# A change to a kernel

A Trainium2 kernel in raw Bass. Each change is traced through the code before it is run; then its result is given, and at the end why.

## The inputs

From the reference program:

~~~python
D_MODEL = 1024
BATCH = 1
SEQ = 512
DEPTH = 2
D_MIX = D_MODEL
D_CONV = D_MIX // 4
D_LRU = D_MIX // 4
D_ATTN = D_MIX // 2
CONV_KERNEL = 31
LRU_HEADS = 4
LRU_HEAD_DIM = D_LRU // LRU_HEADS
LRU_CONV = 4
LRU_C = 8.0
HEAD_DIM = 64
N_Q_HEADS = D_ATTN // HEAD_DIM
N_KV_HEADS = 2
GQA_REP = N_Q_HEADS // N_KV_HEADS
KV_DIM = N_KV_HEADS * HEAD_DIM
WINDOW = 128
BLOCK = 128
REL_BUCKETS = 32
REL_MAX_DIST = 128
D_FF = 2816
ALPHA = (2.0 * DEPTH) ** 0.25
BETA = (8.0 * DEPTH) ** -0.25
LN_EPS = 1e-5
D_IN = 2 * D_CONV + 2 * D_LRU + D_ATTN + 2 * KV_DIM
DEPTH_2 = 1
CTX_LEN = 256
GRID_W = 64
CHUNK = 128
ROWS_PER_CHUNK = CHUNK // GRID_W
EPS = 1e-6
SSD_HEAD_DIM = 64
SSD_HEADS = D_MODEL // SSD_HEAD_DIM
SSD_WIDTH = SSD_HEADS * SSD_HEAD_DIM
SSD_GROUPS = 4
SSD_STATE = 128
SSD_CONV = 3
DT_MIN = 0.001
DT_MAX = 0.1
GN = SSD_GROUPS * SSD_STATE
N_XBC = SSD_WIDTH + 2 * GN
N_SCAN = N_XBC + 2 * SSD_HEADS
MLP_WIDTH = D_MODEL
MLP_GROUP_DIM = 128
N_EXPERTS = 16
def setup_inputs(seed=0):
    out = dict(first_inputs(seed))
    for name, value in second_inputs(seed + 1).items():
        if name != "x":
            out[name + "_2"] = value
    return out
def setup_inputs(seed=0):
    import zlib
    import numpy as np
    out = dict(_drawn_inputs(seed))
    spreads = {}
    factors = {'lru_bx': 8.0, 'attn_sinks': 6.59, 'c_ctx_2': 2.76, 'd_skip_2': 8.0}
    for name, (base, spread) in spreads.items():
        noise = np.random.default_rng([zlib.crc32(name.encode()), seed]).standard_normal(out[name].shape)
        drawn = base * np.exp(spread * noise) if base else spread * noise
        out[name] = __import__('jax').numpy.asarray(drawn.astype(out[name].dtype))
    for name, factor in factors.items():
        out[name] = (out[name] * factor).astype(out[name].dtype)
    return out
~~~

## The kernel

This version passes the check below. Parts that the changes do not touch are left out, as marked.

~~~python
import concourse.bass as bass
from concourse import mybir
from contextlib import ExitStack
import numpy as np
def first_block_program(nc, d, mem):
    f32 = mybir.dt.float32
    ALU, ACT, AX = mybir.AluOpType, mybir.ActivationFunctionType, mybir.AxisListType
    ALPHA = (2.0 * 2) ** 0.25
    L, KT, FT, T = 2, 8, 22, 512
    HEADS, WIN = 8, 128
    SLOTS, HT, HK = 4, T // 2, FT // 2
    ctx = ExitStack()
    with ctx:
        arena, psum, scratch = mem["arena"], mem["psum"], mem["scratch"]
        cursor = [0]
        def place(*shape):
            size = int(np.prod(shape))
            v = arena[:, cursor[0]:cursor[0] + size]
            cursor[0] += size
            assert cursor[0] <= mem["size"], cursor[0]
            if len(shape) == 2:
                return v.rearrange("p (a b) -> p a b", b=shape[1])
            if len(shape) == 3:
                return v.rearrange("p (a b c) -> p a b c", b=shape[1], c=shape[2])
            return v
        def sem(name):
            return mem["sem"](name)
        xT = place(KT, T)
        ident = place(128)
        mod = place(49, 2)
        params2 = place(160)
        rT = place(KT, T)
        ring = [place(2048) for _ in range(SLOTS)]
        wsum_at = cursor[0]
# ... lines 35 to 42 left out
        lam_y, lam_z, lam_q, lam_s = place(L, 2), place(L, 2), place(L, 2), place(L, 2)
        sinks = place(L * HEADS)
        gate_w = place(4, 128)
        band = place(HEADS, 2 * WIN)
        acc = place(T)
# ... lines 48 to 58 stand in the diff
        blocks = [place(5, HT) for _ in range(2)]
        end = cursor[0]
        cursor[0] = hid_at
# ... lines 62 to 66 left out
        r_gate, i_gate, decay, mult = (place(2, T) for _ in range(4))
# ... lines 68 to 73 left out
        cursor[0] = max(cursor[0], end)
# ... lines 75 to 88 left out
        def w_blocks(slot, n):
            return ring[slot][:, 0:n * 512].rearrange("p (d k f c) -> p d k f c", d=2, f=2, c=128)
# ... lines 91 to 96 left out
            return cur[:, c:c + 1]
        x_in, rows_in, more_rows, oh_in, sink_in, e_out, band_in = map(sem, (
# ... lines 99 to 106 stand in the diff
        unit_done, x_ready, silu_done = sem("unit_done"), sem("x_ready"), sem("silu_done")
        sums_ready, xs_ready, hid_ready, first_ready, r_ready = map(sem, (
            "sums_ready", "xs_ready", "hid_ready", "first_ready", "r_ready"))
        cur_ready = sem("cur_ready")
        acc_ready, centre_done, diff_ready, sq_ready, delta_done, delta_sq, var_done, small_var, std_ready = map(
            sem, ("acc_ready", "centre_done", "diff_ready", "sq_ready", "delta_done", "delta_sq",
                  "var_done", "small_var", "std_ready"))
        rstd_small, rstd_done, norm_ready = map(sem, ("rstd_small", "rstd_done", "norm_ready"))
        gw_ready, gw_used, xc_ready, gate_mm, gates_ready, decay_ready, m2_ready, mult_ready = map(
            sem, ("gw_ready", "gw_used", "xc_ready", "gate_mm", "gates_ready", "decay_ready",
                  "m2_ready", "mult_ready"))
        conv_ready, cmean_done, cdiff, csq, cvar_done, cstd, cnorm, y_act, y_dve = map(sem, (
            "conv_ready", "cmean_done", "cdiff", "csq", "cvar_done", "cstd", "cnorm", "y_act",
            "y_dve"))
        s_done, s_used, max_ready, exp_ready, prob_ready, tr_done, pt_ready, o_done, o_used = map(
            sem, ("s_done", "s_used", "max_ready", "exp_ready", "prob_ready", "tr_done",
                  "pt_ready", "o_done", "o_used"))
        UP, OUT = HK, 14
# ... lines 125 to 134 left out
        def landed(g):
            return 16 * sum(loads_of(h) for h in range(g % SLOTS, g + 1, SLOTS))
        NORM_ORDER = (0, 4, 1, 5, 2, 6, 3, 7)
        NORM_AT = (0, 4, 0, 4, 4, 0)
        def set_at(f, m):
            return 4 * ((m + (f == 2)) % 2)
# ... lines 141 to 145 left out
        def _(sp):
            sp.dma_start(x_tok, d["x"][0].rearrange("(t p) n -> p t n", p=128)).then_inc(x_in, 16)
# ... lines 148 to 155 stand in the diff
                to = w_blocks(slot, 4).rearrange("p d k f c -> p (d k) f c")
                for half in range(2):
                    cols = bass.ds((i + half * UP) * 128, 128)
                    sp.dma_start(to[:, :, half, :], tiles(d[name][l, s, :, cols])).then_inc(w_ready[slot], 16)
            def first_loads():
# ... lines 161 to 173 stand in the diff
                    first_loads()
                else:
                    pair(0, at, at, True)
                    pair(1, at + 2, at + 2, True)
                with sp.Fori(1, UP // 2) as i:
                    for p in range(2):
                        pair(i * 2 + p, i * 4 + (at + 2 * p), at + 2 * p, True)
                if f == 0:
                    sp.wait_ge(e_out, 16)
                    sp.dma_start(band, bass.AP(scratch.tensor, scratch.offset + WIN - 1,
# ... lines 184 to 190 stand in the diff
                    sp.wait_ge(unit_done, g - SLOTS + 1)
                    to = w_blocks(g % SLOTS, n).rearrange("p d k f c -> p d k (f c)")
                    for half in range(2):
                        r = (half * HK + k0) * 128
# ... lines 195 to 200 stand in the diff
                    sp.wait_ge(gw_used, l)
                sp.wait_ge(consts, 1)
# ... lines 203 to 207 left out
                for n, (kind, t) in enumerate(MIX):
                    g = mix_at(l) + n
                    slot = g % SLOTS
                    sp.wait_ge(unit_done, g - SLOTS + 1)
                    to = ring[slot][:, 0:KT * 128].rearrange("p (k c) -> p k c", c=128)
                    if kind == "q":
                        for h in range(2):
                            c = 1024 + 64 * (t + 4 * h)
                            sp.dma_start(to[:, :, 64 * h:64 * h + 64], tiles(d["w_in"][l, :, c:c + 64]))\
                              .then_inc(w_ready[slot], 16)
                    else:
                        c = COLS[kind] + 128 * t
                        for h in range(2):
                            sp.dma_start(to[:, 4 * h:4 * h + 4, :],
                                         tiles(d["w_in"][l, 512 * h:512 * h + 512, c:c + 128]))\
                              .then_inc(w_ready[slot], 16)
                for i in range(KT):
                    g = mix_at(l) + OUT + i
                    slot = g % SLOTS
                    sp.wait_ge(unit_done, g - SLOTS + 1)
                    to = ring[slot][:, 0:KT * 128].rearrange("p (k c) -> p k c", c=128)
                    cols = slice(i * 128, i * 128 + 128)
                    sp.dma_start(to[:, 0:4, :], tiles(d["w_out"][l, 0:512, cols])).then_inc(w_ready[slot], 16)
                    for h in range(2):
                        src = d["w_out"][l, 512 + 256 * h:768 + 256 * h, cols]
                        sp.dma_start(to[64 * h:64 * h + 64, 4:8, :],
                                     src.rearrange("(j p) c -> p j c", p=64)).then_inc(w_ready[slot], 16)
                ffn_loads(2 * l + 1)
        @block.gpsimd
        def _(pool):
            pool.memset(gate_w, 0.0)
            pool.memset(onesD, 1.0 / 1024)
            pool.memset(ones256, 1.0 / 256)
            pool.memset(ones768, 1.0 / 768)
# ... lines 242 to 249 stand in the diff
                pool.memset(row_of[32 * g:32 * g + 1, g, :], 1.0)
            pool.drain()
            pool.affine_select(out=ident, in_=ident, compare_op=ALU.not_equal, fill=1.0, base=0,
                               pattern=[[-1, 128]], channel_multiplier=1)
            pool.drain()
            pool.sem_inc(consts, 1)
# ... lines 256 to 271 left out
            for name, n in (("c_2", 8), ("c_ctx_2", 8), ("ada_b_2", 48), ("norm1_w_2", 8), ("norm2_w_2", 8),
                            ("conv_b_2", 16), ("ssd_norm_w_2", 8), ("final_norm_w_2", 8)):
                v = d[name] if len(d[name].shape) == 1 else d[name][0]
                pool.dma_start(rows[at:at + n, 4, :], v.rearrange("(k p) -> k p", p=128)).then_inc(more_rows, 16)
# ... lines 276 to 291 stand in the diff
                        pool.wait_ge(bank_free[0], l * 11 + 7 + i + 1)
                        pool.wait_ge(bank_free[1], l * 11 + 7 + i + 1)
# ... lines 294 to 297 left out
                    else:
                        for k in (2 * i, 2 * i + 1):
                            pool.drain()
                            last = pool.tensor_tensor(acc, acc, rT[:, k, :], ALU.add)
# ... lines 302 to 310 stand in the diff
            pe.sem_inc(set_free[0], 1)
            pe.wait_ge(consts, 1)
            pe.wait_ge(x_in, 16)
            for j, k in enumerate(NORM_ORDER):
                if j >= 2:
                    pe.wait_ge(x_ready, j - 1)
                for t in range(4):
                    mm = pe.transpose(bank(6 + j % 2)[:, t * 128:(t + 1) * 128],
                                      x_tok[:, t, k * 128:(k + 1) * 128], ident)
# ... lines 320 to 322 left out
            for l in range(L):
                pe.transpose(psum[:, 4, l * 132:l * 132 + 70], rows[0:70, 2 * l, :], ident[0:70, 0:70])
                mm = pe.transpose(psum[:, 4, l * 132 + 70:l * 132 + 132], rows[0:62, 2 * l + 1, :],
                                  ident[0:62, 0:62])
            pe.transpose(psum[:, 4, 264:376], rows[0:112, 4, :], ident[0:112, 0:112])
            mm = pe.transpose(psum[:, 4, 376:424], rows[0:48, 5, :], ident[0:48, 0:48])
# ... lines 329 to 338 left out
            def norm_stats(n):
# ... lines 340 to 361 left out
                for g in range(4):
                    mm = pe.matmul(psum[:, at + 3, g * 128:g * 128 + 128], row_of[:, g, :], rstd,
# ... lines 364 to 374 stand in the diff
                        (1, HT, wv[:, 1, k, 1, :], T4), (2, 0, sv[:, 0, k, :], T1),
                        (2, HT, wv[:, 0, k, 1, :], T3))
                for b, c, w, x in left:
# ... lines 378 to 384 stand in the diff
                    if k_waits:
                        pe.wait_ge(xs_ready, f * 4 + k + 1)
# ... lines 387 to 394 stand in the diff
                at = ffn_at(f)
                def pair(i, slot, u):
# ... lines 397 to 404 stand in the diff
                pair(UP - 1, at + 2 * UP - 2, 2 * UP - 2)
                for u in range(DOWN):
                    g = at + 2 * UP + u
                    q, (k0, n) = u // 4, PARTS[u % 4]
                    pe.wait_ge(sums_ready, f * FFN_U + 2 * UP + u + 1)
                    if u % 4 == 0:
                        pe.wait_ge(set_free[q % 2], f * 13 + UP + q // 2 + 1)
                    if u == 13:
                        norm_centre(f // 2 * 3 + f % 2 * 2)
                    wv, sv = w_blocks(g % SLOTS, n), w_sums(u % 2, n)
# ... lines 415 to 424 stand in the diff
                if n:
                    pe.wait_ge(s_used, l * 4 + n)
                if n == 2:
# ... lines 428 to 461 left out
            def mixer(l):
                def unit(n):
                    kind, _ = MIX[n]
                    side, g = n % 2, mix_at(l) + n
                    pe.wait_ge(w_ready[g % SLOTS], landed(g))
# ... lines 467 to 480 left out
                    mm.then_inc(unit_done, 1)
# ... lines 482 to 515 left out
                pe.sem_inc(gw_used, 1)
                for i in range(KT):
                    side, g = i % 2, mix_at(l) + OUT + i
                    pe.wait_ge(w_ready[g % SLOTS], landed(g))
# ... lines 520 to 529 left out
                    mm.then_inc(unit_done, 1)
# ... lines 531 to 536 left out
        def _(act):
# ... lines 538 to 556 left out
            act.wait_ge(consts, 1)
            act.activation(junk, eps_ln, ACT.Silu)
            for j, k in enumerate(NORM_ORDER):
# ... lines 560 to 567 stand in the diff
            act.dma_start(scratch, erow[0:HEADS, :].unsqueeze(1).to_broadcast([HEADS, 128, 3 * WIN]))\
               .then_inc(e_out, 16)
            act.wait_ge(consts, 1)
# ... lines 571 to 574 left out
                       .then_inc(sq_ready, 1)
            def norm(n, g):
                act.wait_ge(diff_ready, n * 4 + 4)
                for k in (6, 7):
                    act.activation(xT[:, k, :], rT[:, k, :], ACT.Square).then_inc(sq_ready, 1)
                act.wait_ge(delta_done, n * 2 + 2)
                act.activation(dsq, psum[:, NORM_AT[n] + 3, 0:128], ACT.Square).then_inc(delta_sq, 1)
                act.wait_ge(small_var, n + 1)
                act.activation(vstd, vstd, ACT.Sqrt, bias=eps_ln).then_inc(std_ready, 1)
                for j, k in enumerate(NORM_ORDER):
                    act.wait_ge(norm_ready, n * KT + j + 1)
                    act.activation(xT[:, k, :], rT[:, k, :], ACT.Identity, bias=col(LNB + g + k),
                                   scale=col(LNG + g + k)).then_inc(x_ready, 1)
            def ffn(f):
                at = ffn_at(f)
                def first_product(m, g, b0):
                    act.wait_ge(unit_done, g + 1)
                    act.copy(blocks[m][:, 4, :], psum[:, b0, 0:HT]).then_inc(first_ready, 1)
                def pair(i, g):
                    first_product(0, g, set_at(f, 0))
                    act.wait_ge(set_free[0], i + (f * 13 + 2))
                    act.activation(blocks[0][:, 0:4, :], blocks[0][:, 0:4, :], ACT.Silu).then_inc(silu_done, 1)
                    first_product(1, g + 1, set_at(f, 1))
                with act.Fori(0, UP) as i:
                    pair(i, i * 2 + at)
                n = f // 2 * 3 + f % 2 * 2
                act.activation(junk, eps_ln, ACT.Sqrt)
# ... lines 602 to 607 stand in the diff
                act.wait_ge(max_ready, l * 4 + n + 1)
                first = 0 if n else WIN
# ... lines 610 to 614 left out
            def copies(l, n):
                for r in range(4):
# ... lines 617 to 619 left out
                    act.copy(probT[:, 2 * r:2 * r + 2, first:, :], src[:, :, first:, :])\
                       .then_inc(pt_ready, 1)
                act.wait_ge(o_done, l * 4 + n + 1)
                act.copy(yT[:, 4:8, n * 128:(n + 1) * 128],
                         psum[:, n % 2, :].rearrange("p (j q) -> p j q", q=128)).then_inc(o_used, 1)
            def mixer(l):
                def put(n):
                    kind, t = MIX[n]
                    act.wait_ge(unit_done, mix_at(l) + n + 1)
# ... lines 629 to 651 left out
                for t in range(2):
                    last = act.activation(i_gate[:, t, :], bank(6 + t), ACT.Sigmoid, bias=col(BX + t))
                last.then_inc(gates_ready, 1)
                act.drain()
                for t in range(2):
                    act.activation(decay[:, t, :], r_gate[:, t, :], ACT.Exp, scale=col(C8 + t))
                    last = act.activation(mult[:, t, :], r_gate[:, t, :], ACT.Tanh, scale=col(NC8 + t))
                last.then_inc(decay_ready, 1)
# ... lines 660 to 682 left out
        def _(dve):
# ... lines 684 to 699 left out
            def norm(n, f):
# ... lines 701 to 718 left out
                for k in range(4):
# ... lines 720 to 723 left out
                        minus_delta(k + 2)
                    if f is not None and k:
# ... lines 726 to 739 stand in the diff
                    dve.wait_ge(unit_done, done)
                wv, sv = w_blocks(slot, n), w_sums(side, n)
# ... lines 742 to 748 left out
            def first_sums(f, u):
                g = ffn_at(f) + u
                sums(u, g % SLOTS, 4, landed(g), g - 1 if f == 2 else None)
            def collect(m, ready, b0):
                ps = psum[:, b0:b0 + 4, :].rearrange("p b (h t) -> p (b h) t", h=2)
                out = blocks[m]
                dve.wait_ge(first_ready, ready)
                dve.tensor_tensor(out[:, 0:5:4, :], out[:, 4:5, :].to_broadcast([128, 2, HT]), ps[:, 1:3, :],
                                  ALU.add)
                dve.drain()
                dve.tensor_tensor(out[:, 1:4:2, :], out[:, 4:5, :].to_broadcast([128, 2, HT]), ps[:, 4:6, :],
# ... lines 760 to 762 left out
                dve.tensor_tensor(out[:, 2:4, :], out[:, 3:4, :].to_broadcast([128, 2, HT]), ps[:, 3:5, :],
                                  ALU.add).then_inc(set_free[m], 1)
            def ffn(f):
                at = ffn_at(f)
                def pair(i, slot, g, loaded, last):
                    for m in range(2):
                        if last:
                            n = at + 2 * UP + m
# ... lines 771 to 781 stand in the diff
                    four = hid[:, B11:B11 + 4, h, :].rearrange("p b o t -> p b (o t)")
                    dve.tensor_tensor(four, blocks[0][:, 0:4, :], blocks[1][:, 0:4, :], ALU.mult)
# ... lines 784 to 791 left out
                with dve.Fori(0, UP // 2) as i:
# ... lines 793 to 796 left out
                pair(UP - 1, at + 2 * UP - 2, at + 2 * UP - 2, None, True)
                n = f // 2 * 3 + f % 2 * 2
                for u in range(DOWN):
                    g, q = at + 2 * UP + u, u // 4
                    if u + 2 < DOWN:
                        sums(u % 2, (g + 2) % SLOTS, PARTS[(u + 2) % 4][1], landed(g + 2), g + 1)
                    elif f == 1 and u + 2 == DOWN:
# ... lines 804 to 815 stand in the diff
                        dve.scalar_tensor_tensor(
                            out=rT[:, 2 * q:2 * q + 2, :].rearrange("p a b -> p (a b)"), in0=two,
# ... lines 818 to 820 left out
            def scores(l, n):
# ... lines 822 to 827 left out
                dve.tensor_reduce(mx[:, b, :], p, AX.X, ALU.max)
# ... lines 829 to 843 left out
            def taps(out, pad, n, w, bias):
                for c in range(n):
                    for t in range(2):
                        src = pad[:, t, c:c + T]
                        if c == 0:
                            last = dve.tensor_scalar(out[:, t, :], src, col(w + t), col(bias + t),
                                                     ALU.mult, ALU.add)
                        else:
                            last = dve.scalar_tensor_tensor(out=out[:, t, :], in0=src,
# ... lines 853 to 858 left out
            def mixer(l):
# ... lines 860 to 873 left out
                def recurrent_in(t):
                    n = 10 + t
                    dve.wait_ge(unit_done, mix_at(l) + n + 1)
# ... lines 877 to 915 left out
                for i in range(KT):
                    dve.wait_ge(unit_done, mix_at(l) + OUT + i + 1)
# ... lines 918 to 929 left out
            dve.tensor_copy(params2, psum[:, 4, 264:424]).then_inc(par2_ok, 1)
# ... lines 931 to 937 left out
            dve.sem_inc(set_free[1], 1)
# ... lines 939 to 960 left out
            dve.scalar_tensor_tensor(out=lam_s, in0=lam, scalar=0.0, in1=lam_s, op0=ALU.min,
                                     op1=ALU.subtract)
# ... lines 963 to 971 stand in the diff
                ffn(2 * l)
                mixer(l)
                ffn(2 * l + 1)
def second_mixer_program(nc, d, mem):
    f32 = mybir.dt.float32
    ALU, ACT, AX = mybir.AluOpType, mybir.ActivationFunctionType, mybir.AxisListType
    KT, T, C = 8, 512, 256
    NT, NC, CH = 4, 2, 128
# ... lines 980 to 983 left out
    with ctx:
        arena, psum = mem["arena"], mem["psum"]
        cursor = [0]
        def place(*shape):
            size = int(np.prod(shape))
            v = arena[:, cursor[0]:cursor[0] + size]
            cursor[0] += size
            assert cursor[0] <= mem["size"], cursor[0]
            if len(shape) == 2:
                return v.rearrange("p (a b) -> p a b", b=shape[1])
            if len(shape) == 3:
                return v.rearrange("p (a b c) -> p a b c", b=shape[1], c=shape[2])
            return v
        def sem(name):
            return mem["sem"]("m_" + name)
        res = place(KT, T)
        ident = place(128)
        mod = place(49, 2)[:, 1:, :]
# ... lines 1002 to 1035 left out
        before = arena[:, scan_at:scan_at + 4096]
# ... lines 1037 to 1056 left out
        HT = T // 2
# ... lines 1058 to 1081 left out
        s = {n: sem(n) for n in names}
        w_ready = [sem("w_ready0"), sem("w_ready1")]
        bank_free = [sem("bank_free0"), sem("bank_free1")]
        unit_done = s["unit_done"]
# ... lines 1086 to 1090 left out
        joint_in = [sem("joint_in0"), sem("joint_in1"), sem("joint_in2")]
# ... lines 1092 to 1095 left out
        def _(sp):
            def slot_free(pair, side):
                sp.wait_ge(unit_done, 2 * pair + side + 1)
            def tiles(w):
                return w.rearrange("(k p) c -> p k c", p=128)
# ... lines 1101 to 1120 left out
            sp.dma_start(w_dt, tiles(d["w_in_2"][0, :, 2048:2080])).then_inc(s["wdt_in"], 16)
# ... lines 1122 to 1143 left out
            def joint_load(u, name, c0):
                if u:
                    sp.wait_ge(unit_done, JOINT + u)
# ... lines 1147 to 1163 left out
        def _(pool):
# ... lines 1165 to 1171 left out
            pool.sem_inc(s["ones_ok"], 1)
# ... lines 1173 to 1175 left out
            pool.sem_inc(s["pads_ok"], 1)
# ... lines 1177 to 1189 left out
            pool.sem_inc(s["consts"], 1)
# ... lines 1191 to 1204 left out
        def _(pe):
            pe.sem_inc(unit_done, 2)
            pe.sem_inc(bank_free[0], 1)
            pe.sem_inc(bank_free[1], 1)
# ... lines 1209 to 1237 left out
            def units(pair0, n, x, width):
                with pe.Fori(0, n) as i:
                    for side in range(2):
# ... lines 1241 to 1244 left out
                        mm.then_inc(unit_done, 1)
# ... lines 1246 to 1263 left out
            def unit(m, x, ready=None):
# ... lines 1265 to 1271 left out
                mm.then_inc(unit_done, 1)
# ... lines 1273 to 1317 left out
            pe.wait_ge(s["consts"], 1)
# ... lines 1319 to 1357 left out
            def v_half(j):
# ... lines 1359 to 1373 left out
                mm.then_inc(unit_done if half else s["vh_done"], 1)
# ... lines 1375 to 1417 left out
            def joint_unit(u, x, x_sum):
                m = u % 2
                wv, sv, b0 = w_blocks(u), wsum[m], 4 * m
# ... lines 1421 to 1436 left out
                mm.then_inc(unit_done, 1)
# ... lines 1438 to 1453 left out
        def _(act):
# ... lines 1455 to 1459 left out
            def scan_units(pair0, n, pad, width, dst, tile0=0):
                act.wait_ge(s["pads_ok"], 1)
                with act.Fori(0, n) as i:
                    for side in range(2):
                        act.wait_ge(unit_done, (i + pair0) * 2 + side + 3)
                        act.copy(pad[:, side, 1:1 + width], psum[:, side, 0:width]).then_inc(bank_free[side], 1)
# ... lines 1466 to 1478 left out
            def token_copies(n, round0):
                for r in range(3 * n):
# ... lines 1481 to 1483 left out
                    act.copy(to, bank(6 + r % 2)).then_inc(s["tr_used"], 1)
# ... lines 1485 to 1515 left out
            def u_out(m, k):
                act.wait_ge(unit_done, m + 3)
# ... lines 1518 to 1520 left out
            def decay_matrices(n):
# ... lines 1522 to 1528 left out
                for way, m, ready in ((1, db, "fb_ready"), (0, df, "ff_ready")):
                    for h in range(4):
                        at = H * way + 4 * g + h
                        last = act.activation(m[:, b, h, :], m[:, b, h, :], ACT.Exp,
                                              bias=nacum[:, c, at:at + 1])
                    last.then_inc(s[ready], 1)
            decay_matrices(0)
            for n in range(NT * G):
                if n + 1 < NT * G:
                    decay_matrices(n + 1)
                if n < 8:
                    at, half = n // 2, n % 2
                    if half:
                        act.wait_ge(unit_done, VP * 2 + at + 3)
# ... lines 1543 to 1549 left out
                if n == 8:
                    act.drain()
                    act.sem_inc(s["v_gelu"], 1)
            act.wait_ge(s["ws_tr"], 1)
            for r in range(2):
                last = act.copy(ws_T[:, 4 * r:4 * r + 4, :].rearrange("p a b -> p (a b)"), bank(2 + r))
            last.then_inc(s["ws_ok"], 1)
            act.wait_ge(s["v_mean"], 1)
            for t in range(NT):
                if t:
                    act.drain()
                last = act.activation(sq_v, v_tok[:, t, :], ACT.Square, accum_out=v_var[:, t:t + 1])
# ... lines 1562 to 1567 left out
            for n in range(8):
                act.wait_ge(unit_done, ZP * 2 + n + 3)
                if n >= 2:
                    act.wait_ge(s["z_ok"], n - 1)
                act.activation(z_s[:, n % 2, :], bank(n % 2), ACT.Silu).then_inc(bank_free[n % 2], 1)
# ... lines 1573 to 1577 left out
            for u in range(20):
                act.wait_ge(unit_done, JOINT + u + 3)
                act.copy(blocks[u % 4][:, 4, :], psum[:, 4 * (u % 2), 0:HT]).then_inc(s["first_ok"], 1)
# ... lines 1581 to 1585 left out
        def _(dve):
# ... lines 1587 to 1601 left out
            dve.sem_inc(s["rootl_ok"], 1)
# ... lines 1603 to 1606 left out
            dve.sem_inc(s["zero_ok"], 1)
# ... lines 1608 to 1637 left out
            def scan_units(pair0, n, pad, width, tile0=0):
                with dve.Fori(0, n) as i:
                    for side in range(2):
# ... lines 1641 to 1644 left out
                        for c in (1, 2):
                            dve.drain()
                            last = dve.scalar_tensor_tensor(out=o, in0=pad[:, side, c:c + width], scalar=w[c],
                                                            in1=o, op0=ALU.mult, op1=ALU.add)
                        last.then_inc(s["conv_done"], 1)
# ... lines 1650 to 1670 left out
            def pass_state(k):
# ... lines 1672 to 1677 left out
                b0 = st_banks(k)[0]
# ... lines 1679 to 1685 left out
            dve.sem_inc(s["rootc_ok"], 1)
# ... lines 1687 to 1692 left out
            dve.sem_inc(s["dt_part_ok"], 1)
# ... lines 1694 to 1704 left out
            dve.wait_ge(s["consts"], 1)
# ... lines 1706 to 1723 left out
            def masked(n):
# ... lines 1725 to 1728 left out
                for m, at, mask in ((df, 2 + 3 * b, mask_f), (db, 3 + 3 * b, mask_b)):
                    last = dve.tensor_tensor(m[:, b, :, :], psum[:, at, :].rearrange("p (h i) -> p h i", i=CH),
                                             mask.unsqueeze(1).to_broadcast([128, 4, CH]), ALU.add)
                last.then_inc(s["tm_ready"], 1)
# ... lines 1733 to 1744 left out
            def skip(n):
# ... lines 1746 to 1748 left out
                for t in range(2):
                    k = 2 * g + t
                    last = dve.scalar_tensor_tensor(out=y[:, k, chunk], in0=xbc[:, k, chunk],
# ... lines 1752 to 1754 left out
                last.then_inc(s["y_used"], 1)
# ... lines 1756 to 1768 left out
            for t in range(NT):
                last = dve.tensor_scalar(v_tok[:, t, :], v_tok[:, t, :], v_sum[:, t:t + 1], None, ALU.subtract)
            last.then_inc(s["v_mean"], 1)
# ... lines 1772 to 1798 left out
            def weight_sums(u):
                side = u % 2
                dve.wait_ge(joint_in[(u + 2) % 3], u // 3 * 32 + 32)
                if u >= 2:
                    dve.wait_ge(unit_done, JOINT + u + 1)
# ... lines 1804 to 1852 left out
            for u in range(20):
# ... lines 1854 to 1870 left out
                elif u % 4 >= 2:
# ... lines 1872 to 1876 left out
                    if u % 4 == 3:
                        other = blocks[2][:, 0:4, :].rearrange("p b t -> p (b t)")
# ... lines 1879 to 1887 left out
def experts_program(nc, d, mem):
    f32 = mybir.dt.float32
    ALU, ACT, AX = mybir.AluOpType, mybir.ActivationFunctionType, mybir.AxisListType
    KT, T, NT, E, CAP, D = 8, 512, 4, 16, 64, 1024
    PAIRS, SLOTS = E // 2, 12
    ctx = ExitStack()
    with ctx:
        arena, psum = mem["arena"], mem["psum"]
        cursor = [0]
        def place(*shape):
            size = int(np.prod(shape))
            v = arena[:, cursor[0]:cursor[0] + size]
            cursor[0] += size
            assert cursor[0] <= mem["size"], cursor[0]
            if len(shape) == 2:
                return v.rearrange("p (a b) -> p a b", b=shape[1])
            if len(shape) == 3:
                return v.rearrange("p (a b c) -> p a b c", b=shape[1], c=shape[2])
            return v
        res = place(KT, T)
        ident = place(128)
        mod = place(49, 2)[:, 1:, :]
# ... lines 1910 to 1947 left out
        s = {n: mem["sem"]("e_" + n) for n in (
# ... lines 1949 to 1953 left out
        w_ready = [mem["sem"](f"e_w_ready{i}") for i in range(SLOTS)]
        block = ctx.enter_context(nc.Block())
        @block.sync
        def _(sp):
# ... lines 1958 to 1963 left out
            with sp.Fori(0, PAIRS) as q:
                for u in range(3 * KT):
# ... lines 1966 to 1968 left out
                    sp.dma_start(ring[u % SLOTS], src.rearrange("e p c -> p e c"))\
                      .then_inc(w_ready[u % SLOTS], 16)
# ... lines 1971 to 1975 left out
        def _(pool):
# ... lines 1977 to 1981 left out
            pool.sem_inc(s["consts"], 1)
        @block.tensor
        def _(pe):
            pe.sem_inc(s["unit_used"], SLOTS)
            pe.sem_inc(s["y_free"], 1)
# ... lines 1987 to 2103 left out
        def _(act):
# ... lines 2105 to 2130 left out
            def gathered():
                for k in range(4):
                    last = act.activation(xg[:, k, :], psum[:, 4, k * 128:(k + 1) * 128], ACT.Identity,
# ... lines 2134 to 2165 left out
        def _(dve):
# ... lines 2167 to 2225 left out
            for e0, e1 in ((0, 2), (2, E)):
                for t in range(NT):
                    last = dve.tensor_tensor(one_hot[:, t, e0 * CAP:e1 * CAP].rearrange("p (e c) -> p e c", c=CAP),
# ... lines 2229 to 2234 left out
            def gathered():
                for k in range(4, KT):
                    last = dve.tensor_scalar(xg[:, k, :], psum[:, 5, (k - 4) * 128:(k - 3) * 128],
# ... lines 2238 to 2302 left out
def build(nc, d):
    f32 = mybir.dt.float32
    size = 53000
    scratch = nc.dram_tensor("band_scratch", (8, 128, 384), f32, kind="Internal").ap()
    d["res_scratch"] = nc.dram_tensor("residual_scratch", (128, 8, 512), f32, kind="Internal").ap()
    with ExitStack() as ctx:
        mem = {"arena": ctx.enter_context(nc.sbuf_tensor("arena", [128, size], f32)),
               "psum": ctx.enter_context(nc.psum_tensor("psum", [128, 8, 512], f32)),
               "scratch": scratch, "size": size}
        for program in (first_block_program, second_mixer_program, experts_program):
            sems = []
            def sem(name):
                sems.append(nc.alloc_semaphore(name))
                return sems[-1]
            mem["sem"] = sem
# ... lines 2318 to 2334 left out
~~~

## The check

Each version is built for the chip and then run in the instruction-level simulator with its race detector on. The run must end, and the outputs must be finite and agree with the reference within bounds. A version can fail by a data race, a semaphore race, a deadlock, NaN or inf, wrong values, a read of memory that it has not written, or a refusal by the build. The simulator fills memory that was never written with NaN and refuses most reads of bytes that still belong to an earlier tile.

## Change 1, to the kernel above

~~~diff
--- before.py
+++ after.py
@@ -48,11 +48,10 @@
         junk = place(1)
         dsq, vstd, rstd = place(128), place(128), place(128)
         eps_ln, eps_conv = place(1), place(1)
-        silu_c = place(2, KT)
-        ada_slot = place(KT, 128)
-        ada_prod = place(2, KT, 128)
-        ada_acc = place(2, 128)
-        ones_col = place(1)
+        silu_c = place(KT, 32)
+        ada_slot = place(KT, 256)
+        ada_part = place(256)
+        ada_rows = place(4, 128)
         mx, nmx, esink, esum, rsum = (place(2, HEADS) for _ in range(5))
         hid_at = cursor[0]
         hid = place(7, HK, HT)
@@ -99,8 +98,8 @@
             "x_in", "rows_in", "more_rows", "oh_in", "sink_in", "e_out", "band_in"))
         consts, x_tr, par_tr, par_ok, e_mm, e_ok, y_exp, y_in, lam_ok = map(sem, (
             "consts", "x_tr", "par_tr", "par_ok", "e_mm", "e_ok", "y_exp", "y_in", "lam_ok"))
-        ada_in, ada_prods, ada_ready, silu_ok, par2_ok = map(sem, (
-            "ada_in", "ada_prods", "ada_ready", "silu_ok", "par2_ok"))
+        ada_in, ada_mm, ada_out, ada_rows_in, ada_tr, silu_ok, par2_ok = map(sem, (
+            "ada_in", "ada_mm", "ada_out", "ada_rows_in", "ada_tr", "silu_ok", "par2_ok"))
         w_ready = [sem(f"w_ready{i}") for i in range(SLOTS)]
         bank_free = [sem("bank_free0"), sem("bank_free1")]
         set_free = [sem("set_free0"), sem("set_free1")]
@@ -148,8 +147,15 @@
             def tiles(w):
                 return w.rearrange("(k p) c -> p k c", p=128)
             def ada_load(a):
-                sp.wait_ge(ada_prods, a + 1)
-                sp.dma_start(ada_slot, tiles(d["ada_w_2"][0, :, bass.ds(a * 128, 128)])).then_inc(ada_in, 16)
+                if a:
+                    sp.wait_ge(ada_mm, a)
+                sp.dma_start(ada_slot, tiles(d["ada_w_2"][0, :, a * 256:a * 256 + 256])).then_inc(ada_in, 16)
+            def ada_send(a):
+                sp.wait_ge(ada_out, a + 1)
+                for g in range(4):
+                    sp.dma_start(ada_rows[4 * a:4 * a + 4, g, :].rearrange("(w h) c -> w h c", h=2),
+                                 ada_part[32 * g:32 * g + 2, :].rearrange("w (h c) -> w h c", h=2))\
+                      .then_inc(ada_rows_in, 16)
             def up_load(l, s, name, i, g, slot, waits):
                 if waits:
                     sp.wait_ge(unit_done, g - SLOTS + 1)
@@ -161,13 +167,10 @@
                 for i in range(2):
                     up_load(0, 0, "ffn_w_gate", i, 2 * i, 2 * i, False)
                     up_load(0, 0, "ffn_w_up", i, 2 * i + 1, 2 * i + 1, False)
-                    if i == 0:
-                        ada_load(0)
-                ada_load(1)
+                ada_load(0)
             def ffn_loads(f):
                 l, s, at = f // 2, f % 2, ffn_at(f)
                 def pair(i, g, slot, waits):
-                    ada_load(i + f * 12)
                     up_load(l, s, "ffn_w_gate", i, g, slot % SLOTS, waits)
                     up_load(l, s, "ffn_w_up", i, g + 1, (slot + 1) % SLOTS, waits)
                 if f == 0:
@@ -184,7 +187,6 @@
                                                [[3 * WIN - 1, 128], [128 * 3 * WIN, HEADS], [1, 2 * WIN]]))\
                       .then_inc(band_in, 16)
                 pair(UP - 1, at + 2 * UP - 2, at + 2 * UP - 2, True)
-                ada_load(f * 12 + UP)
                 for u in range(DOWN):
                     g = at + 2 * UP + u
                     q, (k0, n) = u // 4, PARTS[u % 4]
@@ -195,6 +197,11 @@
                         sp.dma_start(to[:, half, :, :],
                                      tiles(d["ffn_w_down"][l, s, r:r + n * 128, q * 256:q * 256 + 256]))\
                           .then_inc(w_ready[g % SLOTS], 16)
+                    if u >= 4 and u % 2 == 0:
+                        a = 6 * f + (u - 4) // 2
+                        if a + 1 < 24:
+                            ada_load(a + 1)
+                        ada_send(a)
             for l in range(L):
                 ffn_loads(2 * l)
                 if l:
@@ -242,8 +249,7 @@
             pool.memset(eps_ln, 1e-5 / ALPHA ** 2)
             pool.memset(row_of, 0.0)
             pool.memset(eps_conv, 1e-5)
-            pool.memset(ones_col, 1.0)
-            pool.memset(ada_acc, 0.0)
+            pool.memset(silu_c, 0.0)
             pool.memset(ident, 0.0)
             pool.drain()
             for g in range(4):
@@ -276,16 +282,6 @@
                 at += n
             pool.dma_start(rows[0:48, 5, :], d["conv_w_2"][0].rearrange("s (k p) -> (s k) p", p=128))\
               .then_inc(more_rows, 16)
-            pool.sem_inc(ada_prods, 1)
-            pool.wait_ge(silu_ok, 1)
-            def ada_products(a):
-                pool.wait_ge(ada_in, a * 16 + 16)
-                pool.wait_ge(ada_ready, a + 1)
-                for w in range(2):
-                    last = pool.tensor_tensor(ada_prod[:, w, :, :], ada_slot,
-                                              silu_c[:, w, :].unsqueeze(2).to_broadcast([128, KT, 128]),
-                                              ALU.mult)
-                last.then_inc(ada_prods, 1)
             def sum_tiles(l, n):
                 for i in range(3):
                     if n == 1:
@@ -302,9 +298,6 @@
                 last.then_inc(acc_ready, 1)
             for l in range(L):
                 for n in range(3):
-                    if n != 1:
-                        with pool.Fori(0, UP + 1) as i:
-                            ada_products(i + (2 * l + n // 2) * 12)
                     sum_tiles(l, n)
         @block.tensor
         def _(pe):
@@ -364,11 +357,29 @@
                                    start=True, stop=True)
                 mm.then_inc(rstd_done, 1)
                 keep_clock(2 if n % 3 == 1 else 4 - at, (1, 7, 7)[n % 3])
-            def ada_column(a, b0):
-                pe.wait_ge(ada_ready, a + 2)
-                for w in range(2):
-                    pe.matmul(psum[:, b0 + 3, HT + w:HT + w + 1], ada_acc[:, w, :], ones_col,
-                              start=False, stop=True, skip_group_check=True)
+            def ada_chunk(f, j):
+                a, q = 6 * f + j, j // 2
+                other = j % 2
+                b = set_at(f, (q + other) % 2) + 3
+                pe.wait_ge(ada_in, 16 * a + 16)
+                if a == 0:
+                    pe.wait_ge(silu_ok, 1)
+                else:
+                    pe.wait_ge(ada_out, a)
+                if other:
+                    pe.wait_ge(set_free[(q + 1) % 2], f * 13 + UP + (q + 1) // 2 + 1)
+                for h in range(2):
+                    for g in range(4):
+                        mm = pe.matmul(psum[32 * g:32 * g + 32, b, HT:], silu_c[:, 4 * h + g, :],
+                                       ada_slot[:, 4 * h + g, :], start=(h == 0 and other == 1), stop=(h == 1),
+                                       skip_group_check=True)
+                mm.then_inc(ada_mm, 1)
+            def ada_columns():
+                pe.wait_ge(ada_rows_in, 64 * 24)
+                for g in range(4):
+                    mm = pe.matmul(psum[:, set_at(3, 1) + 3, HT:HT + 96], ada_rows[0:96, g, :], ident[0:96, 0:96],
+                                   start=False, stop=(g == 3), skip_group_check=True)
+                mm.then_inc(ada_tr, 1)
             def products(b0, wv, sv, k, right, first, last):
                 left = ((0, 0, wv[:, 0, k, 0, :], B11), (0, HT, wv[:, 1, k, 0, :], B21),
                         (3, 0, sv[:, 2, k, :], B22), (1, 0, sv[:, 1, k, :], T2),
@@ -378,7 +389,7 @@
                     mm = pe.matmul(psum[:, b0 + b, c:c + HT], w, right(x), start=(first and c == 0),
                                    stop=last, skip_group_check=True)
                 return mm
-            def up_unit(f, m, slot, k_waits, column):
+            def up_unit(f, m, slot, k_waits):
                 b0 = set_at(f, m)
                 wv, sv = w_blocks(slot, 4), w_sums(m, 4)
                 for k in range(4):
@@ -387,8 +398,6 @@
                     right = {B11: xT[:, k, 0:HT], B21: xT[:, k + 4, 0:HT], B22: xT[:, k + 4, HT:],
                              T1: x_sum[:, 0, k, 0, :], T3: x_sum[:, 0, k, 1, :],
                              T2: x_sum[:, 1, k, 0, :], T4: x_sum[:, 1, k, 1, :]}
-                    if k == 3 and column is not None:
-                        ada_column(column, b0)
                     mm = products(b0, wv, sv, k, right.get, k == 0, k == 3)
                 mm.then_inc(unit_done, 1)
             def ffn(f):
@@ -397,8 +406,7 @@
                     for m in range(2):
                         pe.wait_ge(sums_ready, u + (f * FFN_U + m + 1))
                         pe.wait_ge(set_free[m], i + (f * 13 + 1))
-                        up_unit(f, m, (slot + m) % SLOTS, slot == at and m == 0,
-                                i + f * 12 if m else None)
+                        up_unit(f, m, (slot + m) % SLOTS, slot == at and m == 0)
                 with pe.Fori(0, UP // 2) as i:
                     for p in range(2):
                         pair(i * 2 + p, at + 2 * p, i * 4 + 2 * p)
@@ -415,10 +423,12 @@
                     for k in range(n):
                         if q == 0:
                             pe.wait_ge(hid_ready, f * HK + k0 + k + 1)
-                        if q == 1 and k0 + k == HK - 1:
-                            ada_column(f * 12 + UP, set_at(f, 1))
                         mm = products(set_at(f, q % 2), wv, sv, k, lambda b: hid[:, b, k0 + k, :],
                                       k0 + k == 0, k0 + k == HK - 1)
+                        if k == 0 and u % 2 == 0 and u < 12:
+                            ada_chunk(f, u // 2)
+                        if k == 0 and u == 14 and f == 3:
+                            ada_columns()
                     mm.then_inc(unit_done, 1)
                 norm_stats(f // 2 * 3 + f % 2 * 2)
             def scores(l, n):
@@ -560,8 +570,8 @@
                 act.wait_ge(x_tr, j + 1)
                 act.copy(xT[:, k, :], bank(6 + j % 2)).then_inc(x_ready, 1)
             act.wait_ge(par2_ok, 1)
-            act.activation(silu_c.rearrange("p w k -> p (w k)"), params2[:, 0:16], ACT.Silu)\
-               .then_inc(silu_ok, 1)
+            act.activation(silu_c[:, :, 0:2].rearrange("p k w -> p w k"),
+                           params2[:, 0:16].rearrange("p (w k) -> p w k", w=2), ACT.Silu).then_inc(silu_ok, 1)
             act.wait_ge(y_in, 1)
             act.activation(lam_y, lam_y, ACT.Exp).then_inc(y_exp, 1)
             act.wait_ge(e_ok, 1)
@@ -602,6 +612,13 @@
                 for q in range(4):
                     if q == 3:
                         early_squares(n)
+                    else:
+                        for j in (2 * q, 2 * q + 1):
+                            a, b = 6 * f + j, set_at(f, (q + j) % 2) + 3
+                            act.wait_ge(ada_mm, a + 1)
+                            if a:
+                                act.wait_ge(ada_rows_in, 64 * a)
+                            act.copy(ada_part, psum[:, b, HT:]).then_inc(ada_out, 1)
                     first_product(q % 2, at + 2 * UP + 4 * q + 3, set_at(f, q % 2))
                 norm(n, f % 2 * 16)
             def exps(l, n):
@@ -726,14 +743,12 @@
                         x_sums(k - 1, n * KT + 8 + 2 * k)
                 if f is not None:
                     x_sums(3, n * KT + 16)
-            def put_modulation(a, b):
-                dve.tensor_tensor(mod[:, bass.ds(a + 1, 1), :].rearrange("p a b -> p (a b)"),
-                                  psum[:, b, HT:HT + 2],
-                                  params2[:, bass.ds(a + 16, 1)].to_broadcast([128, 2]), ALU.add)
-            def ada_reduce(a):
-                dve.wait_ge(ada_prods, a + 2)
-                dve.tensor_reduce(ada_acc, ada_prod.rearrange("p w k c -> p w c k"), AX.X, ALU.add)\
-                   .then_inc(ada_ready, 1)
+            def put_modulation(b):
+                dve.wait_ge(ada_tr, 1)
+                dve.tensor_tensor(mod[:, 1:49, :].rearrange("p (c h) w -> p c w h", h=2),
+                                  psum[:, b, HT:HT + 96].rearrange("p (c w h) -> p c w h", w=2, h=2),
+                                  params2[:, 16:64].rearrange("p (c h) -> p c h", h=2).unsqueeze(2)
+                                  .to_broadcast([128, 24, 2, 2]), ALU.add)
             def sums(side, slot, n, loaded, done):
                 dve.wait_ge(w_ready[slot], loaded)
                 if done is not None:
@@ -771,11 +786,7 @@
                             sums(m, n % SLOTS, PARTS[m][1], landed(n), g + (m + 1))
                         else:
                             sums(m, (slot + 2 + m) % SLOTS, 4, loaded[m], g + (m + 1))
-                        if m:
-                            put_modulation(i + f * 12, set_at(f, 1) + 3)
                         collect(m, i * 2 + (f * 26 + m + 1), set_at(f, m))
-                        if m == 0:
-                            ada_reduce(i + f * 12)
                     dve.drain()
                     dve.wait_ge(silu_done, i + (f * UP + 1))
                     h = bass.ds(i, 1)
@@ -804,12 +815,9 @@
                         first_sums(f + 1, 0)
                     if u == 12:
                         early_diffs(n)
-                    if u == 4:
-                        ada_reduce(f * 12 + UP)
+                    if u == 14 and f == 3:
+                        put_modulation(set_at(f, 1) + 3)
                     if u % 4 == 3:
-                        if q == 1:
-                            dve.wait_ge(unit_done, g + 1)
-                            put_modulation(f * 12 + UP, set_at(f, 1) + 3)
                         collect(q % 2, f * 26 + 2 * UP + q + 1, set_at(f, q % 2))
                         dve.drain()
                         two = blocks[q % 2][:, 0:4, :].rearrange("p b t -> p (b t)")
@@ -963,9 +971,6 @@
             dve.drain()
             dve.tensor_scalar(pv[:, :, C8:C8 + 2], lam_s, 8.0, None, ALU.mult)
             dve.tensor_scalar(pv[:, :, NC8:NC8 + 2], lam_s, -8.0, None, ALU.mult)
-            dve.wait_ge(consts, 1)
-            dve.drain()
-            dve.sem_inc(ada_ready, 1)
             for l in range(L):
                 dve.wait_ge(x_ready, l * 24 + 8)
                 dve.tensor_copy(cur, params[:, l * CL:(l + 1) * CL]).then_inc(cur_ready, 1)
~~~

### Trace

1. The diff in order.
- `silu_c` becomes 8x32, `ada_slot` 8x256; `ada_part` (256) and `ada_rows` (4x128) are new; `ada_prod`, `ada_acc`, `ones_col` go.
- Semaphores `ada_mm`, `ada_out`, `ada_rows_in`, `ada_tr` replace `ada_prods`, `ada_ready`.
- SP: `ada_load` takes 256 columns; `ada_send` issues four SBUF-to-SBUF DMAs; both move into the down loop at u = 4, 6, ..., 14.
- Pool: `silu_c` is zeroed; the products are gone.
- PE: `ada_chunk` at u = 0, 2, ..., 10 and `ada_columns` at f = 3, u = 14, in the HT half of bank set+3.
- ACT: strided Silu; PSUM copies into `ada_part`.
- DVE: one `put_modulation`; the reduces and `ada_ready` increments are gone.

2. Space. The old buffers held 16+1024+2048+256+1 = 3345 floats. The new ones hold 256+2048+256+512 = 3072. It shrinks.

3. First writers. Is `silu_c` written before the matmul reads all 32 columns? Pool zeroes it before its drain and `pool.sem_inc(consts, 1)`. ACT has passed `act.wait_ge(consts, 1)` before it writes columns 0:2, and PE waits `silu_ok` at a = 0. `ada_slot` is covered by `ada_in` 16*a+16. This closes.

4. Deadlock at f = 0. PE u=0 needs `ada_in` 16, from `first_loads`. ACT j=0 needs `ada_mm` 1 and copies, so `ada_out` = 1. SP at u=4 needs unit u=0 done, loads a=1 (`ada_mm` 1) and sends a=0 (`ada_out` 1). PE u=2 needs `ada_in` 32 and `ada_out` 1, both available. ACT j=1 needs `ada_mm` 2 and `ada_rows_in` 64. In the middle, PE u=6 (j=3) needs `ada_in` 64, issued at SP u=8 once unit u=4 is done, `ada_out` 3, and `set_free[0]` at UP+2, given by DVE's collect after unit 3. Last, PE u=10 needs `ada_in` 96, issued at SP u=12 after unit u=8. SP u=14 loads a=6 for the next f after `ada_mm` 6. At f=3, a=23, `a + 1 < 24` stops the load. `ada_columns` waits 64*24 = 1536, and 24 sends of four DMAs give exactly that. No cycle.

5. Written-bits. For j=0, does `start=False` add to old data? The k=0 product carries `start` for bank b0+3 at c=0 over 128 partitions. The Trainium skill's PSUM page says this clears the whole 2 KiB bank on each quadrant written, so the HT columns are overwritten at h=0 and added to at h=1. Each g writes its own quadrant. For j=1, `start=True` falls on the other set's bank, whose group ended and which `set_free` released. For f=3, u=14, the start at u=12 cleared bank 7. The arithmetic of the accumulation holds.

6. The index sum. Quadrant g holds the contributions of k=g and k=4+g; `ada_columns` sums g = 0..3 through `ident`. Output column 4a+2w+h agrees with `"p (c w h) -> p c w h"` in `put_modulation`, whose `mod` view is row 1+2c+h. Correct if the rows arrive.

7. Is ACT's new PSUM read ordered against PE? ACT runs `act.wait_ge(ada_mm, a + 1)` and `act.copy(ada_part, psum[:, b, HT:])`. At f=0, q=0, j=0, b = set_at(0,0)+3 = 3. `ada_mm` is raised by the last chunk matmul, inside unit u=0 right after k=0. PE then goes on with k=1 of the same unit: `products(set_at(f, 0), ...)` includes `(3, 0, sv[:, 2, k, :], B22)`, which writes bank 3, columns 0:256, all partitions. No line makes PE wait for `ada_out` 1 before k=1; the first such wait is in chunk 1 at u=2. At f=0 the waits on `hid_ready` concern values already produced by the up pairs or by DVE, and none depends on ACT's copy.

8. Do disjoint columns save it? That PSUM page says a TensorE write and a ScalarE read in one bank and one quadrant at once collide even at disjoint columns, and that ordering must go by bank x quadrant. Here both cover partitions 0-127 of bank 3. The copy reads 256 columns while unit 0 and then unit 1 keep writing the bank, so this is an unordered pair in the first down phase. The removed DVE code had `dve.wait_ge(unit_done, g + 1)` before its read at q=1, and the pair reads followed `sums`, which waited on `unit_done`. Of those waits, the one at q=1 went with the removed block.

9. The odd chunks. For j=1, ACT reads bank 7 while PE works on set 0. At u=4 PE starts set 1 with k=0 into bank 7, and its `ada_out` wait (chunk 2) comes only after that product. ACT's copy 1 also depends on `ada_rows_in` 64, so this pair is unordered too. At f=3, `put_modulation` waits `ada_tr`, then reads bank 7 while PE continues u=14, k=1 into bank 7. Same form, third place.

10. `ada_send` addressing. The destination `ada_rows[4 * a:4 * a + 4, g, :].rearrange("(w h) c -> w h c", h=2)` has dim 0 stepping two partitions and dim 1 stepping one. The skill's DMA page says an SBUF-side pattern takes its partition from dim 0 only and applies later steps inside that partition's row. On the chip h=1 would step 53000 floats along partitions 4a and 4a+2, leaving rows 4a+1 and 4a+3 unwritten, which `ada_rows[0:96, g, :]` then reads. Whether the simulator shows this is not stated. It comes after the first copy in any case.

11. Reuse of `ada_part` and `ada_slot`. ACT waits `ada_rows_in` 64*a, which is all four sends of each earlier a. `ada_load(a+1)` waits `ada_mm` a+1. Each closes.

12. Weighing. Counts, bits and progress hold. The earliest fault is ACT's read of bank 3 during PE's continuing writes to it, with no ordering edge and overlap on practically any schedule. The DMA destination is a second, later fault that would give unwritten rows or wrong modulation. The forecast is a report of unordered PSUM bank access; the remaining doubt is whether disjoint columns are let through.

Verdict before the run: it fails with a data race (chance of passing: 17 in 100).

### Result

The version was refused by the build.

~~~text
AssertionError: Cannot rearrange SBTensorHandle or PSumTensorHandle across different partitions
  line 144, in first_block_program: @block.sync
  line 206, in _: ffn_loads(2 * l)
  line 204, in ffn_loads: ada_send(a)
  line 156, in ada_send: sp.dma_start(ada_rows[4 * a:4 * a + 4, g, :].rearrange("(w h) c -> w h c", h=2),
~~~

## Trying a fix

Step 10 found this line: the destination `ada_rows[4 * a:4 * a + 4, g, :].rearrange("(w h) c -> w h c", h=2)` splits the partition dimension. The build refuses it at line 156. Each half h needs its own DMA onto two adjacent rows, with matching counts and column order.

~~~diff
--- before.py
+++ after.py
@@ -154,7 +154,8 @@
                 sp.wait_ge(ada_out, a + 1)
                 for g in range(4):
-                    sp.dma_start(ada_rows[4 * a:4 * a + 4, g, :].rearrange("(w h) c -> w h c", h=2),
-                                 ada_part[32 * g:32 * g + 2, :].rearrange("w (h c) -> w h c", h=2))\
-                      .then_inc(ada_rows_in, 16)
+                    for h in range(2):
+                        sp.dma_start(ada_rows[4 * a + 2 * h:4 * a + 2 * h + 2, g, :],
+                                     ada_part[32 * g:32 * g + 2, 128 * h:128 * h + 128])\
+                          .then_inc(ada_rows_in, 16)
             def up_load(l, s, name, i, g, slot, waits):
                 if waits:
@@ -376,5 +377,5 @@
                 mm.then_inc(ada_mm, 1)
             def ada_columns():
-                pe.wait_ge(ada_rows_in, 64 * 24)
+                pe.wait_ge(ada_rows_in, 128 * 24)
                 for g in range(4):
                     mm = pe.matmul(psum[:, set_at(3, 1) + 3, HT:HT + 96], ada_rows[0:96, g, :], ident[0:96, 0:96],
@@ -618,5 +619,5 @@
                             act.wait_ge(ada_mm, a + 1)
                             if a:
-                                act.wait_ge(ada_rows_in, 64 * a)
+                                act.wait_ge(ada_rows_in, 128 * a)
                             act.copy(ada_part, psum[:, b, HT:]).then_inc(ada_out, 1)
                     first_product(q % 2, at + 2 * UP + 4 * q + 3, set_at(f, q % 2))
@@ -746,8 +747,7 @@
             def put_modulation(b):
                 dve.wait_ge(ada_tr, 1)
-                dve.tensor_tensor(mod[:, 1:49, :].rearrange("p (c h) w -> p c w h", h=2),
-                                  psum[:, b, HT:HT + 96].rearrange("p (c w h) -> p c w h", w=2, h=2),
-                                  params2[:, 16:64].rearrange("p (c h) -> p c h", h=2).unsqueeze(2)
-                                  .to_broadcast([128, 24, 2, 2]), ALU.add)
+                dve.tensor_tensor(mod[:, 1:49, :],
+                                  psum[:, b, HT:HT + 96].rearrange("p (k w) -> p k w", w=2),
+                                  params2[:, 16:64].unsqueeze(2).to_broadcast([128, 48, 2]), ALU.add)
             def sums(side, slot, n, loaded, done):
                 dve.wait_ge(w_ready[slot], loaded)
~~~

Each DMA now moves two adjacent partitions of 128 floats, with no partition split. Row 4a+2h+w makes column 2k+w for k = 2a+h, which the new `put_modulation` view reads. Eight DMAs per send give 128 per a and 3072 at the end, and no space is added. The larger risk is the one this refusal hid: the reads of bank set+3 in steps 7 to 9 beside running products, if the detector goes by bank instead of by bytes. Chance of passing: 56 in 100.

The patched version failed with a data race.

~~~text
RaceCondition: Single-core race (core 0)
READ(arena) without proper synchronization with prior op WRITE(arena) which is DVE instruction #51, but this READ is only synchronized with DVE instructions through #50.
Prior Instruction I-5606 : DVE TensorScalarPtr out=[dt.float32@arena_set+20870:[[53000, 128], [136, 2], [1, 2]]] in=[dt.float32@arena_set+21158:[[53000, 128], [1, 4]], 8] op0=AluOpType.mult reverse0=False op1=AluOpType.bypass reverse1=False apply_transpose=False is_tensor_scalar_addr=False is_scalar_tensor_tensor=False is_tensor_tensor_scan=False negate_second_output=False 
Current Instruction I-5609 : DVE TensorCopy wait:S[x_ready]>=8 out=[dt.float32@arena_set+21010:[[53000, 128], [1, 136]]] in=[dt.float32@arena_set+20738:[[53000, 128], [1, 136]]]  update:S[cur_ready]++1
~~~

### A second try, on top of the first

The refusal is gone, and a fault it hid now shows. Prior instruction I-5606 is the DVE multiply by 8 into `pv[:, :, C8:C8 + 2]`, at arena offset 20870. Current instruction I-5609, `dve.tensor_copy(cur, params[:, l * CL:(l + 1) * CL])`, reads 136 floats from 20738 and so covers 20870 and 20871. Its `x_ready` wait concerns ACT and does not drain DVE. Change 1 removed the `dve.drain()` that stood between them along with the `ada_ready` increment, so only that line returns. The order missing in steps 7 to 9 is the same kind of gap: PE must wait for `ada_out` after each chunk, and for DVE's read after `ada_columns`, before it writes that bank again.

~~~diff
--- before.py
+++ after.py
@@ -376,4 +376,5 @@
                                        skip_group_check=True)
                 mm.then_inc(ada_mm, 1)
+                pe.wait_ge(ada_out, a + 1)
             def ada_columns():
                 pe.wait_ge(ada_rows_in, 128 * 24)
@@ -382,4 +383,5 @@
                                    start=False, stop=(g == 3), skip_group_check=True)
                 mm.then_inc(ada_tr, 1)
+                pe.wait_ge(ada_tr, 2)
             def products(b0, wv, sv, k, right, first, last):
                 left = ((0, 0, wv[:, 0, k, 0, :], B11), (0, HT, wv[:, 1, k, 0, :], B21),
@@ -749,5 +751,6 @@
                 dve.tensor_tensor(mod[:, 1:49, :],
                                   psum[:, b, HT:HT + 96].rearrange("p (k w) -> p k w", w=2),
-                                  params2[:, 16:64].unsqueeze(2).to_broadcast([128, 48, 2]), ALU.add)
+                                  params2[:, 16:64].unsqueeze(2).to_broadcast([128, 48, 2]), ALU.add)\
+                   .then_inc(ada_tr, 1)
             def sums(side, slot, n, loaded, done):
                 dve.wait_ge(w_ready[slot], loaded)
@@ -972,4 +975,5 @@
             dve.tensor_scalar(pv[:, :, C8:C8 + 2], lam_s, 8.0, None, ALU.mult)
             dve.tensor_scalar(pv[:, :, NC8:NC8 + 2], lam_s, -8.0, None, ALU.mult)
+            dve.drain()
             for l in range(L):
                 dve.wait_ge(x_ready, l * 24 + 8)
~~~

The drain completes both `pv` writes before the copy. The new PE waits keep products off a bank that ACT or DVE still reads. They could deadlock, but copy a needs only send a-1, which SP issues after the down unit two before the chunk's own; DVE reaches `put_modulation` without unit 14. `ada_tr` reaches 2 only after DVE has passed its wait for 1. What remains is any ordering in left-out lines that leaned on removed waits. Chance of passing: 72 in 100.

The patched version passed the check.

The run confirms that the drain and the split sends pass the check; it was not run on a chip. No run tested the PSUM waits alone. For odd chunks the wait comes earlier than needed, since their bank is next written two units later. "Copy a needs only send a-1" is false: ACT also needs `ada_mm` and, for q above 0, the preceding `first_product`.

## Why change 1 failed

Two faults stood one behind the other. The rule for the first is the assertion's own: an SBUF or PSUM handle may not be rearranged across partitions. It is applied while `@block.sync` is traced, at a = 0 and g = 0, before any program exists. The source pattern splits only the free axis and is allowed. Step 10 took such a pattern to build and to mis-address; for this `rearrange` the builder refuses first. Before the change no row had to be moved between partitions here.

The second is a read after a write on one engine. The Trainium skill's Vector engine page says that program order alone does not make such a read safe, and that one DVE op can read stale what the op before it wrote. The check asks for a drain or a semaphore wait between them, and the wait on `x_ready` counts ACT's work, not the `pv` writes. In that page's runs one DVE op in between also removed the stale read; the multiply by 8 has one, but the multiply by -8.0 stands directly before the copy in DVE's program. The removed line served this pair as well as the `ada_ready` increment that followed it.

On a chip. The build refuses this version, so no program exists and nothing reaches a chip.

The trace in hindsight. Step 10 quoted the failing line and saw the partition split. It then took the pattern to build and set it aside with "It comes after the first copy in any case". A builder check comes before every copy. Step 12 repeated the ranking and chose the bank conflict.

The second fault was printed too. Step 1 noted that the `ada_ready` increments were gone, but no step asked what the `dve.drain()` beside the last of them had also ordered: the writes into `pv` just above it and the copy of `params` just below.

Steps 7 to 9 traced the bank conflict from the printed lines: nothing there orders the ACT copy of `psum[:, b, HT:]` against the next products in the same bank. No run reported it: the first two stopped at other faults, and the patched version has the waits. Whether the checker objects to disjoint columns of one bank therefore stays open. The bit counts of step 5 hold. Step 6's index sum held for the old row order; the patched version uses row 4a+2h+w, with a matching view in `put_modulation`.

To carry over. When a change adds a `rearrange` on an SBUF or PSUM slice, check first whether it splits or moves the partition axis; such a view can be refused while the kernel is built, ahead of any race. When it removes a drain or a wait, check which accesses above that line touch the same bytes as accesses below it, at least one of the two a write, not only the code removed with it.
